# A change to a kernel

A Trainium2 kernel in Tile. Each change is traced through the code before it is run; then its result is given, and at the end why.

## The inputs

From the reference program:

~~~python
D_MODEL = 1024
BATCH = 1
SEQ = 2048
DEPTH = 1
DEC_BATCH = 8
DEC_SEQ = 4
PAST_LEN = 16384
PAGE_SIZE = 128
CHUNK = 128
A_WIDTH = D_MODEL // 2
A_GROUPS = 4
A_GDIM = A_WIDTH // A_GROUPS
POOL_WINDOWS = (2, 4, 8, 16)
B_GROUPS = len(POOL_WINDOWS)
B_WIDTH = D_MODEL // 4
B_GDIM = B_WIDTH // B_GROUPS
POOL_STATE = max(POOL_WINDOWS) - 1
MEM_LEN = 256
C_HEADS = 4
C_WIDTH = D_MODEL // 4
C_HEAD_DIM = C_WIDTH // C_HEADS
N_BRANCH = 3
D_IN = 2 * A_WIDTH + B_WIDTH + C_WIDTH + N_BRANCH * D_MODEL
D_FF = ((8 * D_MODEL // 3) + 127) // 128 * 128
CONV_W = 3
EPS = 1e-6
kernel_name = "hybrid_gmlp_pool_memxattn_decoder_step"
_drawn_inputs = setup_inputs
def setup_inputs(seed: int = 0) -> dict:
    key = jax.random.key(seed)
    ks = jax.random.split(key, 29)
    f32 = jnp.float32
    def nrm(k, shape, scale=1.0):
        return jax.random.normal(k, shape, f32) * scale
    def gain(k, shape):
        return 1.0 + 0.05 * jax.random.normal(k, shape, f32)
    L = DEPTH
    return {
        'x_prompt': nrm(ks[0], (BATCH, SEQ, D_MODEL)),
        'x_sample': nrm(ks[1], (DEC_BATCH, DEC_SEQ, D_MODEL)),
        'mem_prompt': nrm(ks[2], (BATCH, MEM_LEN, D_MODEL)),
        'cache_mem_k': nrm(ks[3], (L, DEC_BATCH, MEM_LEN, C_HEADS, C_HEAD_DIM)),
        'cache_mem_v': nrm(ks[4], (L, DEC_BATCH, MEM_LEN, C_HEADS, C_HEAD_DIM)),
        'state_pool': nrm(ks[5], (L, DEC_BATCH, POOL_STATE, B_WIDTH)),
        'state_conv': nrm(ks[6], (L, DEC_BATCH, CONV_W - 1, D_FF)),
        'norm_mix_pre': gain(ks[7], (L, D_MODEL)),
        'norm_mix_post': gain(ks[8], (L, D_MODEL)),
        'norm_ffn_pre': gain(ks[9], (L, D_MODEL)),
        'norm_ffn_post': gain(ks[10], (L, D_MODEL)),
        'w_in': nrm(ks[11], (L, D_MODEL, D_IN), D_MODEL ** -0.5),
        'b_gate': nrm(ks[12], (L, N_BRANCH * D_MODEL), 0.01),
        'gmlp_ln_g': gain(ks[13], (L, A_WIDTH)),
        'gmlp_ln_b': nrm(ks[14], (L, A_WIDTH), 0.01),
        'w_spatial': nrm(ks[15], (L, A_GROUPS, CHUNK, CHUNK), CHUNK ** -0.5),
        'b_spatial': gain(ks[16], (L, A_GROUPS, CHUNK)),
        'w_pool': nrm(ks[17], (L, B_GROUPS, B_GDIM, B_GDIM), B_GDIM ** -0.5),
        'pool_scale': gain(ks[18], (L, B_WIDTH)),
        'mem_norm': gain(ks[19], (L, D_MODEL)),
        'w_mem_kv': nrm(ks[20], (L, D_MODEL, 2 * C_WIDTH), D_MODEL ** -0.5),
        'w_branch_a': nrm(ks[21], (L, A_WIDTH, D_MODEL), A_WIDTH ** -0.5),
        'w_branch_b': nrm(ks[22], (L, B_WIDTH, D_MODEL), B_WIDTH ** -0.5),
        'w_branch_c': nrm(ks[23], (L, C_WIDTH, D_MODEL), C_WIDTH ** -0.5),
        'w_out': nrm(ks[24], (L, D_MODEL, D_MODEL), D_MODEL ** -0.5),
        'w_up': nrm(ks[25], (L, D_MODEL, 2 * D_FF), D_MODEL ** -0.5),
        'conv_w': nrm(ks[26], (L, CONV_W, D_FF), CONV_W ** -0.5),
        'conv_b': nrm(ks[27], (L, D_FF), 0.01),
        'w_down': nrm(ks[28], (L, D_FF, D_MODEL), D_FF ** -0.5),
    }
def setup_inputs(seed=0):
    import zlib
    import numpy as np
    out = dict(_drawn_inputs(seed))
    spreads = {}
    factors = {'b_gate': 8.0, 'gmlp_ln_b': 6.026, 'conv_b': 8.0}
    for name, (base, spread) in spreads.items():
        noise = np.random.default_rng([zlib.crc32(name.encode()), seed]).standard_normal(out[name].shape)
        drawn = base * np.exp(spread * noise) if base else spread * noise
        out[name] = __import__('jax').numpy.asarray(drawn.astype(out[name].dtype))
    for name, factor in factors.items():
        out[name] = (out[name] * factor).astype(out[name].dtype)
    return out
~~~

## The kernel

This version passes the check below. Parts that the changes do not touch are left out, as marked.

~~~python
from contextlib import ExitStack
from functools import partial
import concourse.bass as bass
import concourse.tile as tile
from concourse import mybir
from concourse.masks import make_identity
from concourse._compat import with_exitstack
F32 = mybir.dt.float32
F32R = mybir.dt.float32r
AF = mybir.ActivationFunctionType
ALU = mybir.AluOpType
AX = mybir.AxisListType
P = 128
D = 1024
SEQ = 2048
NB = 4
TB = 512
NTT = 4
NS = 32
SB = 1
AW = 512
BW = 256
M = 256
DFF = 2816
NF = DFF // P
EPS = 1e-6
PSTATE = 15
NTB = TB + NS
NFM = 2 * P + NS
FSB = 1024
GRP = 2
def subs_of(n):
    k = -(-n // 512)
    step = n // k
    return [(i * step, step) for i in range(k)]
@with_exitstack
def decoder_step(ctx: ExitStack, tc: tile.TileContext, A: dict, O: dict):
    nc = tc.nc
    V, S, G, T, DMA = nc.vector, nc.scalar, nc.gpsimd, nc.tensor, nc.sync
    PS = bass.MemoryType.PSUM
    ctx.enter_context(nc.allow_non_contiguous_dma(reason="weight column blocks"))
    perm = ctx.enter_context(tc.tile_pool(name="perm", bufs=1))
    big = ctx.enter_context(tc.tile_pool(name="big", bufs=6))
    rawp = ctx.enter_context(tc.tile_pool(name="rawp", bufs=2))
    ring = ctx.enter_context(tc.tile_pool(name="ring", bufs=3))
    stat = ctx.enter_context(tc.tile_pool(name="stat", bufs=4))
    w4 = ctx.enter_context(tc.tile_pool(name="w4", bufs=4))
    psm = ctx.enter_context(tc.tile_pool(name="psm", bufs=5, space=PS))
    pst = ctx.enter_context(tc.tile_pool(name="pst", bufs=3, space=PS))
    hdp = ctx.enter_context(tc.tile_pool(name="hdp", bufs=1, space=bass.MemoryType.DRAM))
    def mm():
        return psm.tile([P, 512], F32, name="mm", tag="mm")
    def tp():
        return pst.tile([P, 512], F32, name="tp", tag="tp")
    hd = [hdp.tile([P, D], F32, name=f"hd{i}") for i in range(SEQ // P)]
    hds = hdp.tile([NS, D], F32, name="hds")
    x2 = A["x_prompt"].rearrange("b t d -> (b t) d")
    xs2 = A["x_sample"].rearrange("b t d -> (b t) d")
    w_in = A["w_in"][0].rearrange("(k p) c -> p k c", p=P)
# ... lines 60 to 65 left out
    ident = perm.tile([P, P], F32, name="ident")
    make_identity(nc, ident)
    mhalf = perm.tile([P, 1], F32, name="mhalf")
    G.memset(mhalf, -0.5)
    def load_raw(*parts):
        r = rawp.tile([P, 2048], F32, name="raw", tag="raw")
        o = 0
        views = []
        for ap in parts:
            n = ap.shape[1] * ap.shape[2]
            v = r[:, o:o + n].rearrange("p (a b) -> p a b", a=ap.shape[1])
            DMA.dma_start(v, ap)
            views.append(v)
            o += n
        return r, views
    def split_unit(src):
        a, b = src.shape[1], src.shape[2]
        u = ring.tile([P, 2, 1024], F32R, name="u", tag="u")
        uv = u.rearrange("p s (a b) -> p s a b", a=a)
        S.copy(uv[:, 0], src)
        V.tensor_tensor(uv[:, 1], src, uv[:, 0].bitcast(F32), ALU.subtract)
        return uv
    def pair_units(ap):
        _, (v,) = load_raw(ap)
        return lambda i: split_unit(v[:, :, i * P:(i + 1) * P])
    def xk(halves, k, hl, c0, n):
        per = halves[0].shape[2]
        return halves[k // per][:, hl, k % per, c0:c0 + n]
    def mtile(ps, u, xT, c0, n, ks=range(8)):
        ks = list(ks)
        for i, k in enumerate(ks):
            T.matmul(ps, lhsT=u[:, 0, k], rhs=xk(xT, k, 0, c0, n), start=i == 0, stop=False)
            T.matmul(ps, lhsT=u[:, 0, k], rhs=xk(xT, k, 1, c0, n), start=False, stop=False)
            T.matmul(ps, lhsT=u[:, 1, k], rhs=xk(xT, k, 0, c0, n), start=False, stop=i == len(ks) - 1)
    def tok_mm(ps, lh, ll, wh, wl, first, last):
        T.matmul(ps, lhsT=lh, rhs=wh, start=first, stop=False)
        T.matmul(ps, lhsT=lh, rhs=wl, start=False, stop=False)
        T.matmul(ps, lhsT=ll, rhs=wh, start=False, stop=last)
    def rstd_of(ss, n, scale):
        r = stat.tile([P, 1], F32, name="rs", tag="rs")
        G.tensor_scalar(r[:n], ss, scale, EPS, ALU.mult, ALU.add)
        r2 = stat.tile([P, 1], F32, name="rs2", tag="rs2")
        G.tensor_tensor(r2[:n], r[:n], mhalf[:n], ALU.pow)
        return r2[:n]
    def row_bcast(pool, src, name, tag=None):
        t = pool.tile([P, src.shape[-1]], F32, name=name, tag=tag or name)
        DMA.dma_start(t, src.partition_broadcast(P) if len(src.shape) == 1 else src.broadcast_to([P, src.shape[-1]]))
        return t
    def row_rstd(y, n):
        ss2 = stat.tile([P, 2], F32, name="ss2", tag="ss2")
        for ch in range(2):
            jk = tp()
            S.activation(jk[:n], y[:, ch * 512:(ch + 1) * 512], AF.Square, accum_out=ss2[:n, ch:ch + 1])
        return rstd2(ss2, n)
    def rstd2(ss2, n):
        ss = stat.tile([P, 1], F32, name="ss", tag="ss")
        G.tensor_tensor(ss[:n], ss2[:n, 0:1], ss2[:n, 1:2], ALU.add)
        return rstd_of(ss[:n], n, 1.0 / D)
    def norm_transpose(src, n, grow, dst, c0, loaded=False):
        if loaded:
            xt = src
        else:
            xt = w4.tile([P, D], F32, name="xt", tag="w4")
            DMA.dma_start(xt[:n], src)
        r = row_rstd(xt[:n], n)
        V.scalar_tensor_tensor(xt[:n], xt[:n], r, grow[:n], ALU.mult, ALU.mult)
        per = dst[0].shape[2]
        for q in range(2):
            t = tp()
            for i in range(4):
                k = 4 * q + i
                T.transpose(t[:, i * n:(i + 1) * n], xt[:n, k * P:(k + 1) * P], ident[:n, :n])
            for h in range(4 // per):
                d = dst[(4 * q) // per + h]
                tv = t[:, h * per * n:(h + 1) * per * n].rearrange("p (k c) -> p k c", c=n)
                S.copy(d[:, 0, :, c0:c0 + n], tv)
                V.tensor_tensor(d[:, 1, :, c0:c0 + n], tv, d[:, 0, :, c0:c0 + n].bitcast(F32), ALU.subtract)
    def w3(ps, wh, wl, xh, xl, first, last):
        T.matmul(ps, lhsT=wh, rhs=xh, start=first, stop=False)
        T.matmul(ps, lhsT=wh, rhs=xl, start=False, stop=False)
        T.matmul(ps, lhsT=wl, rhs=xh, start=False, stop=last)
    def back_rows(fm, c0, n):
        rows = w4.tile([P, D], F32, name="rows", tag="w4")
        for q in range(2):
            t = tp()
            for i in range(4):
                T.transpose(t[:n, i * P:(i + 1) * P], fm[:, 4 * q + i, c0:c0 + n], ident)
            S.copy(rows[:n, q * 512:(q + 1) * 512], t[:n])
        return rows
    def finish(y, n, grow, rsrc, dst, eng, rr=None):
        if rr is None:
            rr = w4.tile([P, D], F32, name="rr", tag="w4")
        DMA.dma_start(rr[:n], rsrc)
        r = row_rstd(y, n)
        V.scalar_tensor_tensor(y, y, r, grow[:n], ALU.mult, ALU.mult)
        eng.tensor_tensor(y, y, rr[:n], ALU.add)
        DMA.dma_start(dst, y)
    vecs = perm.tile([P, 114], F32, name="vecs")
    vb = perm.tile([P, 24], F32, name="vb")
    carry = perm.tile([P, 2, NF], F32, name="carry")
    G.memset(carry, 0.0)
    scT = perm.tile([P, 16, NF], F32, name="scT")
    def stage_h(s):
        fpre = row_bcast(w4, A["norm_ffn_pre"], "fpre", tag="w4")
        hT = [big.tile([P, 2, 2, FSB + NS], F32R, name="hT", tag="half") for _ in range(4)]
        for ti in range(FSB // P):
            norm_transpose(hd[s * (FSB // P) + ti], P, fpre, hT, ti * P)
        if s == 1:
            norm_transpose(hds, NS, fpre, hT, FSB)
        return hT
    with ExitStack() as mctx:
        mc = mctx.enter_context(tc.tile_pool(name="mc", bufs=1, reuse_waits="tile"))
        w2 = mctx.enter_context(tc.tile_pool(name="w2", bufs=10, reuse_waits="tile"))
        ep = mctx.enter_context(tc.tile_pool(name="ep", bufs=1, reuse_waits="tile"))
        kT = mc.tile([P, 2, 2, M], F32R, name="kT")
        Vm = mc.tile([P, 2, M], F32, name="Vm")
        def new_half():
            return big.tile([P, 2, 4, NTB], F32R, name="half", tag="half")
        def stage_x(b):
            xT = [new_half(), new_half()]
            for tt in range(NTT):
                r0 = b * TB + tt * P
                norm_transpose(x_first if r0 == 0 else x2[r0:r0 + P], P, pre_row, xT, tt * P, r0 == 0)
            if b == SB:
                norm_transpose(xs2, NS, pre_row, xT, TB)
            return xT
        C = {}
        def stage_consts():
            vl = w4.tile([P, D], F32, name="vl", tag="w4")
            DMA.dma_start(vl[0:24, 0:P], A["b_gate"][0].rearrange("(r p) -> r p", p=P))
            DMA.dma_start(vl[24:90, 0:P], A["conv_w"][0].rearrange("k (f p) -> (k f) p", p=P))
            DMA.dma_start(vl[90:112, 0:P], A["conv_b"][0].rearrange("(r p) -> r p", p=P))
            DMA.dma_start(vl[112:114, 0:P], A["pool_scale"][0].rearrange("(r p) -> r p", p=P))
            t = tp()
            T.transpose(t[:, 0:114], vl[:114, 0:P], ident[:114, :114])
            V.tensor_copy(vecs, t[:, 0:114])
            V.tensor_scalar(vb, t[:, 0:24], 0.5, None, ALU.mult)
            st = A["state_conv"].rearrange("l b j (f p) -> (l b j f) p", p=P)
            sl_ = w4.tile([P, D], F32, name="stc", tag="w4")
            t = tp()
            for i, (r0, rn) in enumerate(((0, 128), (128, 128), (256, 96))):
                DMA.dma_start(sl_[:rn, i * P:(i + 1) * P], st[r0:r0 + rn])
                T.transpose(t[:, r0:r0 + rn], sl_[:rn, i * P:(i + 1) * P], ident[:rn, :rn])
            V.tensor_copy(scT.rearrange("p r f -> p (r f)"), t[:, 0:352])
            lng = row_bcast(mc, A["gmlp_ln_g"], "lng")
            lnb = row_bcast(mc, A["gmlp_ln_b"], "lnb")
            bsp = mc.tile([P, 4, P], F32, name="bsp")
            DMA.dma_start(bsp, A["b_spatial"].rearrange("o g t -> o (g t)").broadcast_to([P, 4 * P]).rearrange("p (g t) -> p g t", g=4))
            wsT = mc.tile([P, 4, P], F32, name="wsT")
            wsn = w4.tile([P, D], F32, name="wsn", tag="w4")
            wv = wsn[:, 0:512].rearrange("p (g s) -> p g s", g=4)
            DMA.dma_start(wv, A["w_spatial"][0].rearrange("g t s -> t g s"))
            G.affine_select(out=wv, in_=wv, compare_op=ALU.is_ge, fill=0.0, base=0,
                            pattern=[[0, 4], [-1, P]], channel_multiplier=1)
            t = tp()
            for g in range(4):
                T.transpose(t[:, g * P:(g + 1) * P], wv[:, g], ident)
            V.tensor_copy(wsT.rearrange("p g t -> p (g t)"), t)
            wbd = mc.tile([NS, 4, NS], F32, name="wbd")
            wbn = w4.tile([P, D], F32, name="wbn", tag="w4")
            wbv = wbn[:NS, 0:4 * NS].rearrange("p (g s) -> p g s", g=4)
            G.memset(wbv, 0.0)
            for b in range(8):
                DMA.dma_start(wbv[4 * b:4 * b + 4, :, 4 * b:4 * b + 4],
                              A["w_spatial"][0][:, 0:4, 0:4].rearrange("g t s -> t g s"))
            G.affine_select(out=wbv, in_=wbv, compare_op=ALU.is_ge, fill=0.0, base=0,
                            pattern=[[0, 4], [-1, NS]], channel_multiplier=1)
            t = tp()
            for g in range(4):
                T.transpose(t[:NS, g * NS:(g + 1) * NS], wbv[:, g], ident[:NS, :NS])
            V.tensor_copy(wbd.rearrange("p g t -> p (g t)"), t[:NS, 0:4 * NS])
            wpb = mc.tile([P, 2, P], F32, name="wpb")
            G.memset(wpb, 0.0)
            for g in range(4):
                r = (g % 2) * 64
                DMA.dma_start(wpb[r:r + 64, g // 2, r:r + 64], A["w_pool"][0, g])
            icnt = mc.tile([P, 2, PSTATE], F32, name="icnt")
            DMA.dma_start(icnt, A["icnt"])
            hal = mc.tile([P, 2, PSTATE], F32, name="hal")
            G.memset(hal, 0.0)
            post_row = row_bcast(mc, A["norm_mix_post"], "post_row")
            C.update(lng=lng, lnb=lnb, bsp=bsp, wsT=wsT, wbd=wbd, wpb=wpb, icnt=icnt, hal=hal, post_row=post_row)
        def stage_mem():
            mrow = row_bcast(w4, A["mem_norm"], "mrow", tag="w4")
            memT = big.tile([P, 8, M], F32, name="memT", tag="half")
            for mt in range(2):
                xn = w4.tile([P, D], F32, name="xt", tag="w4")
# ... lines 253 to 273 left out
            km = w4.tile([P, D], F32, name="km", tag="w4")
# ... lines 275 to 287 left out
        def win3(ap, nb):
            return ap.rearrange("p (b l) -> p b l", b=nb)
        def pool_mean(E, i, nb, L, out, first):
            def w2v():
                s = w2.tile([P, NTB], F32, name="s", tag="w2")
                return win3(s[:, 0:nb * L], nb)
            Tn = L - PSTATE
            s = w2v()
            if i == 0:
                V.tensor_tensor(s[:, :, 13:L], E[:, :, 13:L], E[:, :, 12:L - 1], ALU.add)
                s2 = w2v()
                V.tensor_tensor(s2[64:, :, 15:L], s[64:, :, 15:L], s[64:, :, 13:L - 2], ALU.add)
                lo, hi, wl, wh = s, s2, 2, 4
            else:
                V.tensor_tensor(s[:, :, 1:L], E[:, :, 1:L], E[:, :, 0:L - 1], ALU.add)
                s4 = w2v()
                V.tensor_tensor(s4[:, :, 3:L], s[:, :, 3:L], s[:, :, 1:L - 2], ALU.add)
                s8 = s
                V.tensor_tensor(s8[:, :, 7:L], s4[:, :, 7:L], s4[:, :, 3:L - 4], ALU.add)
                V.tensor_tensor(s4[64:, :, 15:L], s8[64:, :, 15:L], s8[64:, :, 7:L - 8], ALU.add)
                lo, hi, wl, wh = s8, s4, 8, 16
            for (a, z, sw, w) in ((0, 64, lo, wl), (64, P, hi, wh)):
                V.scalar_tensor_tensor(out[a:z], sw[a:z, :, 15:L], 1.0 / w, E[a:z, :, 15:L],
                                       ALU.mult, ALU.subtract)
                if first:
                    V.tensor_tensor(out[a:z, 0, 0:15], sw[a:z, 0, 15:30], C["icnt"][a:z, i], ALU.mult)
                    V.tensor_tensor(out[a:z, 0, 0:15], out[a:z, 0, 0:15], E[a:z, 0, 15:30], ALU.subtract)
        def mixer(b, xT):
            smp = b == SB
            n_all = NTB if smp else TB
            subs = subs_of(n_all)
            tts = [(tt * P, P) for tt in range(NTT)] + ([(TB, NS)] if smp else [])
            psv = [mm() for _ in tts]
            for kh in range(2):
                _, (wr,) = load_raw(w_in[:, 4 * kh:4 * kh + 4, AW:2 * AW])
                for kq in range(2):
                    u = split_unit(wr[:, 2 * kq:2 * kq + 2])
                    for ti, (c0, n) in enumerate(tts):
                        for k in range(2):
                            kk = 4 * kh + 2 * kq + k
                            tok_mm(psv[ti][:n], xk(xT, kk, 0, c0, n), xk(xT, kk, 1, c0, n),
                                   u[:, 0, k], u[:, 1, k], kk == 0, kk == 7)
            if b == 0:
                stage_consts()
            vns = []
            for ti, (c0, n) in enumerate(tts):
                vg = w2.tile([P, NTB], F32, name="vg", tag="w2")
                vv = vg[:n, 0:AW]
                S.activation(vv, psv[ti][:n], AF.Gelu_apprx_tanh)
                bs = stat.tile([P, 6], F32, name="bs", tag="bs")
                V.bn_stats(bs[:n], vv)
                ba = stat.tile([P, 2], F32, name="ba", tag="ba")
                V.bn_aggr(ba[:n], bs[:n])
                r = rstd_of(ba[:n, 1:2], n, 1.0)
                V.scalar_tensor_tensor(vv, vv, ba[:n, 0:1], C["lng"][:n], ALU.subtract, ALU.mult)
                V.scalar_tensor_tensor(vv, vv, r, C["lnb"][:n], ALU.mult, ALU.add)
                vns.append(vg)
                if c0 == TB:
                    DMA.dma_start(O["new_gmlp_v"].rearrange("l b t c -> (l b t) c"), vv)
            brA, brB = new_half(), new_half()
            pu = pair_units(w_in[:, :, 2 * AW:2 * AW + BW])
            pooled = []
            if smp:
                spn = w4.tile([P, D], F32, name="spn", tag="w4")
                DMA.dma_start(spn[:120, 0:BW], A["state_pool"].rearrange("l b s c -> (l b s) c"))
                DMA.dma_start(O["new_pool_sample"][0][:, 0:11], A["state_pool"][0][:, 4:15])
                nps = w4.tile([P, D], F32, name="nps", tag="w4")
            if b == NB - 1:
                npp = w4.tile([P, D], F32, name="npp", tag="w4")
            for i in range(2):
                u = pu(i)
                E = w2.tile([P, NTB], F32, name="E", tag="w2")[:, 0:PSTATE + TB]
                V.tensor_copy(E[:, 0:PSTATE], C["hal"][:, i])
                if smp:
                    Es = ep.tile([P, 8 * 19], F32, name="Es")
# ... lines 363 to 366 left out
                for (c0, n) in subs:
                    ps = mm()
                    mtile(ps[:, :n], u, xT, c0, n)
                    e = min(c0 + n, TB)
                    S.copy(E[:, PSTATE + c0:PSTATE + e], ps[:, 0:e - c0])
                    if smp and e < c0 + n:
                        V.tensor_copy(Es3[:, :, 15:19], win3(ps[:, e - c0:n], 8))
                V.tensor_copy(C["hal"][:, i], E[:, TB:TB + PSTATE])
                po = w2.tile([P, NTB], F32, name="po", tag="w2")
                pool_mean(win3(E, 1), i, 1, PSTATE + TB, win3(po[:, 0:TB], 1), b == 0)
                if smp:
                    pool_mean(Es3, i, 8, 19, win3(po[:, TB:NTB], 8), False)
                    t = tp()
                    sc = w2.tile([P, NTB], F32, name="sc", tag="w2")
# ... lines 381 to 400 left out
            qq = big.tile([P, 2, 2, NTB], F32R, name="qq", tag="half")
            qT = []
            if smp:
                sw = big.tile([P, 4352], F32, name="sw", tag="half")
# ... lines 405 to 424 left out
            for ti in range(NTT):
# ... lines 426 to 433 left out
                nm = stat.tile([P, 2, 2], F32, name="nm", tag="nm")
                sm = stat.tile([P, 4], F32, name="sm", tag="sm")
                pr = w4.tile([P, 4, M], F32, name="pr", tag="w4")
# ... lines 437 to 445 left out
                pT = w4.tile([P, 4, 2, P], F32, name="pT", tag="w4")
# ... lines 447 to 465 left out
            for gp in range(2):
                pu = pair_units(w_in[:, :, gp * 256:gp * 256 + 256])
                for gi in range(2):
                    g = 2 * gp + gi
                    u = pu(gi)
                    ug = w2.tile([P, NTB], F32, name="ug", tag="w2")
# ... lines 472 to 479 left out
                    av = w2.tile([P, NTB], F32, name="av", tag="w2")
# ... lines 481 to 496 left out
            for jp in range(4):
                c = slice(jp * 256, jp * 256 + 256)
                gates = {}
                for i in range(3):
                    pu = pair_units(w_in[:, :, 1536 + i * D + jp * 256:1536 + i * D + jp * 256 + 256])
                    for jj in range(2):
                        j = 2 * jp + jj
                        u = pu(jj)
                        gt = w2.tile([P, NTB], F32, name="gt", tag="w2")
                        for (c0, n) in subs:
                            ps = mm()
                            mtile(ps[:, :n], u, xT, c0, n)
                            S.activation(gt[:, c0:c0 + n], ps[:, :n], AF.Tanh,
                                         bias=vb[:, i * 8 + j:i * 8 + j + 1], scale=0.5)
                        gates[i, jj] = gt
                r, _ = load_raw(w_a[:, :, c], w_b[:, :, c], w_c[:, :, c])
                rv = r.rearrange("p (k c) -> p k c", k=8)
                for jj in range(2):
# ... lines 515 to 517 left out
                    for (c0, n) in subs:
                        for gt, ks in ((g0, range(4)), (g1, range(4, 6)), (g2, range(6, 8))):
                            ps = mm()
                            mtile(ps[:, :n], u, [brA, brB], c0, n, ks)
                            V.scalar_tensor_tensor(gt[:, c0:c0 + n], gt[:, c0:c0 + n], 1.0, ps[:, :n],
                                                   ALU.add, ALU.mult)
                    V.tensor_tensor(g0[:, 0:n_all], g0[:, 0:n_all], g1[:, 0:n_all], ALU.add)
                    V.tensor_tensor(g0[:, 0:n_all], g0[:, 0:n_all], g2[:, 0:n_all], ALU.add)
                    hi = mg[j // 4][:, 0, j % 4, 0:n_all]
                    S.activation(hi, g0[:, 0:n_all], AF.Copy, scale=0.5)
                    V.scalar_tensor_tensor(mg[j // 4][:, 1, j % 4, 0:n_all], g0[:, 0:n_all], 0.5,
                                           hi.bitcast(F32), ALU.mult, ALU.subtract)
            return mg
        def outproj(b, mg):
            smp = b == SB
            nt = NTT - 2 if smp else NTT
            if b < NB - 1:
                mix = big.tile([P, 4352], F32, name="mix", tag="half")
                mixv = [[mix[:, ti * D + ch * 512:ti * D + (ch + 1) * 512] for ti in range(nt)] for ch in range(2)]
            else:
                mixv = [[w2.tile([P, NTB], F32, name="mixh", tag="w2")[:, 0:512] for _ in range(nt)] for _ in range(2)]
            if smp:
                mixF = mix[:, 2 * D:2 * D + 8 * NFM].rearrange("p (m c) -> p m c", m=8)
            ss2 = [stat.tile([P, 2], F32, name="ss2", tag="ss2") for _ in range(nt)]
            for ch in range(2):
                pso = [mm() for _ in range(nt)]
                if smp:
                    psf = [mm(), mm(), mm(), tp()]
                for kh in range(2):
                    _, (wr,) = load_raw(w_out[:, 4 * kh:4 * kh + 4, ch * 512:(ch + 1) * 512])
                    for kq in range(2):
                        u = split_unit(wr[:, 2 * kq:2 * kq + 2])
                        for k in range(2):
                            kk = 4 * kh + 2 * kq + k
                            for ti in range(nt):
                                tok_mm(pso[ti], xk(mg, kk, 0, ti * P, P), xk(mg, kk, 1, ti * P, P),
                                       u[:, 0, k], u[:, 1, k], kk == 0, kk == 7)
                            if smp:
                                for m in range(4):
                                    w3(psf[m][:, 0:NFM], u[:, 0, k, m * P:(m + 1) * P], u[:, 1, k, m * P:(m + 1) * P],
                                       xk(mg, kk, 0, 2 * P, NFM), xk(mg, kk, 1, 2 * P, NFM), kk == 0, kk == 7)
                for ti in range(nt):
                    S.activation(mixv[ch][ti], pso[ti], AF.Square, accum_out=ss2[ti][:, ch:ch + 1])
                    S.copy(mixv[ch][ti], pso[ti])
                if smp:
                    for m in range(4):
                        (V.tensor_copy if m % 2 else S.copy)(mixF[:, 4 * ch + m], psf[m][:, 0:NFM])
            for ti in range(nt):
                xr = w4.tile([P, D], F32, name="xr", tag="w4")
                DMA.dma_start(xr, x2[b * TB + ti * P:b * TB + (ti + 1) * P])
                r = rstd2(ss2[ti], P)
                for ch in range(2):
                    m_, cs = mixv[ch][ti], slice(ch * 512, (ch + 1) * 512)
                    V.scalar_tensor_tensor(m_, m_, r, C["post_row"][:, cs], ALU.mult, ALU.mult)
                    V.tensor_tensor(m_, m_, xr[:, cs], ALU.add)
                    DMA.dma_start(hd[b * NTT + ti][:, cs], m_)
            if smp:
                for g, n in ((0, P), (1, P), (2, NS)):
                    r0 = b * TB + (2 + g) * P
                    mS = back_rows(mixF, g * P, n)
                    finish(mS[:n], n, C["post_row"], x2[r0:r0 + P] if n == P else xs2,
                           hd[b * NTT + 2 + g] if n == P else hds, V)
        def sample_attn(sw, brB):
            ck = A["cache_mem_k"][0].rearrange("b (a p) h d -> b p a (h d)", p=P)
# ... lines 582 to 597 left out
            nm = stat.tile([P, 1], F32, name="nm1", tag="nm1")
            sm = stat.tile([P, 1], F32, name="sm1", tag="sm1")
            V.tensor_reduce(nm, sc[:, 0:M], AX.X, ALU.max, negate=True)
            S.activation(pr, sc[:, 0:M], AF.Exp, bias=nm, accum_out=sm)
            V.reciprocal(sm, sm)
            V.tensor_scalar(pr, pr, sm, None, ALU.mult)
            t = tp()
            for mt in range(2):
# ... lines 606 to 617 left out
            for hp in range(2):
                for hh in range(2):
                    sl = slice(64 * hh, 64 * hh + 64)
                    hi = win3(brB[sl, 0, 2 + hp, TB:NTB], 8)
                    lo = win3(brB[sl, 1, 2 + hp, TB:NTB], 8)
                    S.copy(hi, aov[sl, :, hp, hh])
                    V.tensor_tensor(lo, aov[sl, :, hp, hh], hi.bitcast(F32), ALU.subtract)
        x_first = w4.tile([P, D], F32, name="xt", tag="w4")
        DMA.dma_start(x_first, x2[0:P])
        pre_row = row_bcast(mc, A["norm_mix_pre"], "pre_row")
        xT_next = stage_x(0)
        for b in range(NB):
            xT = xT_next
            mg = mixer(b, xT)
            if b + 1 < NB:
                xT_next = stage_x(b + 1)
            else:
                hT0 = stage_h(0)
            outproj(b, mg)
    with ExitStack() as fctx:
        fc = fctx.enter_context(tc.tile_pool(name="fc", bufs=1, reuse_waits="tile"))
        ap_ = fctx.enter_context(tc.tile_pool(name="ap", bufs=6, reuse_waits="tile"))
        cp = fctx.enter_context(tc.tile_pool(name="cp", bufs=1, reuse_waits="tile"))
        fpost = row_bcast(fc, A["norm_ffn_post"], "fpost")
        def cw(k, f):
            return vecs[:, 24 + k * NF + f:25 + k * NF + f]
        def conv_out():
            cf = scT.rearrange("p r f -> p (r f)")
            o2 = O["new_conv_sample"].rearrange("l b j (f p) -> (l b j f) p", p=P)
            t = tp()
            ob = w4.tile([P, D], F32, name="ob", tag="w4")
            for i, (r0, rn) in enumerate(((0, 128), (128, 128), (256, 96))):
                T.transpose(t[:rn, i * P:(i + 1) * P], cf[:, r0:r0 + rn], ident)
                V.tensor_copy(ob[:rn, i * P:(i + 1) * P], t[:rn, i * P:(i + 1) * P])
                DMA.dma_start(o2[r0:r0 + rn], ob[:rn, i * P:(i + 1) * P])
            T.transpose(t[:2 * NF, 3 * P:4 * P], carry.rearrange("p j f -> p (j f)"), ident)
            V.tensor_copy(ob[:2 * NF, 3 * P:4 * P], t[:2 * NF, 3 * P:4 * P])
            DMA.dma_start(O["new_conv_prompt"].rearrange("l b j (f p) -> (l b j f) p", p=P),
                          ob[:2 * NF, 3 * P:4 * P])
        def ffn(s, hT, pending):
            smp = s == 1
            n_all = FSB + NS if smp else FSB
            subs = subs_of(n_all)
            ntt = FSB // P
            tts = [(i * P, P) for i in range(ntt)] + ([(FSB, NS)] if smp else [])
            Yb = [big.tile([P, 4352], F32, name="Y", tag="half") for _ in range(2)]
            nt = ntt - 2 if smp else ntt
            Y = [Yb[ti // 4][:, (ti % 4) * D:(ti % 4 + 1) * D] for ti in range(nt)]
            if smp:
                Yf = Yb[1][:, 2 * D:2 * D + 8 * NFM].rearrange("p (m c) -> p m c", m=8)
            ng = NF // GRP
            def up(gidx):
                c = gidx * GRP * P
                gu = pair_units(w_up[:, :, c:c + 256])
                uu = pair_units(w_up[:, :, DFF + c:DFF + c + 256])
                acts = []
                for jj in range(GRP):
                    f = gidx * GRP + jj
                    gE = cp.tile([P, 2 + FSB], F32, name="gE", tag="gE")
                    V.tensor_copy(gE[:, 0:2], carry[:, :, f])
                    if smp:
                        gS = cp.tile([P, 8, 6], F32, name="gS", tag="gS")
                        V.tensor_copy(gS[:, :, 0:2], scT[:, :, f].rearrange("p (b j) -> p b j", j=2))
                    u = gu(jj)
                    for (c0, n) in subs:
                        ps = mm()
                        mtile(ps[:, :n], u, hT, c0, n)
                        e = min(c0 + n, FSB)
                        S.copy(gE[:, 2 + c0:2 + e], ps[:, 0:e - c0])
                        if e < c0 + n:
                            S.copy(gS[:, :, 2:6], win3(ps[:, e - c0:n], 8))
                    V.tensor_copy(carry[:, :, f], gE[:, FSB:FSB + 2])
                    d = cp.tile([P, FSB + NS], F32, name="d", tag="d", bufs=2)
                    V.tensor_scalar(d[:, 0:FSB], gE[:, 0:FSB], cw(0, f), None, ALU.mult)
                    for k in (1, 2):
                        V.scalar_tensor_tensor(d[:, 0:FSB], gE[:, k:k + FSB], cw(k, f), d[:, 0:FSB], ALU.mult, ALU.add)
                    if smp:
                        ds = win3(d[:, FSB:FSB + NS], 8)
                        V.tensor_copy(scT[:, :, f].rearrange("p (b j) -> p b j", j=2), gS[:, :, 4:6])
                        V.tensor_scalar(ds, gS[:, :, 0:4], cw(0, f), None, ALU.mult)
                        for k in (1, 2):
                            V.scalar_tensor_tensor(ds, gS[:, :, k:k + 4], cw(k, f), ds, ALU.mult, ALU.add)
                    S.activation(d[:, 0:n_all], d[:, 0:n_all], AF.Gelu_apprx_tanh, bias=vecs[:, 90 + f:91 + f])
                    u = uu(jj)
                    for (c0, n) in subs:
                        ps = mm()
                        mtile(ps[:, :n], u, hT, c0, n)
                        V.tensor_tensor(d[:, c0:c0 + n], d[:, c0:c0 + n], ps[:, :n], ALU.mult)
                    ah = ap_.tile([P, FSB + NS], F32R, name="ah", tag="a")
                    al = ap_.tile([P, FSB + NS], F32R, name="al", tag="a")
                    S.copy(ah[:, 0:n_all], d[:, 0:n_all])
                    V.tensor_tensor(al[:, 0:n_all], d[:, 0:n_all], ah[:, 0:n_all].bitcast(F32), ALU.subtract)
                    acts.append((ah, al))
                return acts
            def down(gidx, acts):
                _, (wr,) = load_raw(w_down[:, gidx * GRP:(gidx + 1) * GRP])
                us = [split_unit(wr[:, j:j + 1]) for j in range(GRP)]
                def put(yd, ps):
                    if gidx == 0:
                        S.copy(yd, ps)
                    else:
                        V.tensor_tensor(yd, yd, ps, ALU.add)
                last = gidx == ng - 1
                if smp:
                    for m in range(8):
                        ps = mm()
                        for j in range(GRP):
                            ah, al = acts[j]
                            mc_ = slice(m * P, (m + 1) * P)
                            w3(ps[:, 0:NFM], us[j][:, 0, 0, mc_], us[j][:, 1, 0, mc_],
                               ah[:, nt * P:n_all], al[:, nt * P:n_all], j == 0, j == GRP - 1)
                        put(Yf[:, m], ps[:, 0:NFM])
                    if last:
                        for g, n in ((0, P), (1, P), (2, NS)):
                            r0 = s * FSB + (nt + g) * P
                            yr = back_rows(Yf, g * P, n)
                            finish(yr[:n], n, fpost, hd[s * ntt + nt + g] if n == P else hds,
                                   O["y_prompt"][0, r0:r0 + P] if n == P else O["y_sample"].rearrange("b t d -> (b t) d"), G)
                for ti in range(nt):
                    for ch in range(2):
                        ps = mm()
                        cc = slice(ch * 512, (ch + 1) * 512)
                        for j in range(GRP):
                            ah, al = acts[j]
                            tok_mm(ps, ah[:, ti * P:(ti + 1) * P], al[:, ti * P:(ti + 1) * P],
                                   us[j][:, 0, 0, cc], us[j][:, 1, 0, cc], j == 0, j == GRP - 1)
                        put(Y[ti][:, cc], ps)
                    if last:
                        r0 = s * FSB + ti * P
                        fin = partial(finish, Y[ti], P, fpost, hd[s * ntt + ti], O["y_prompt"][0, r0:r0 + P],
                                      G if smp and ti < 3 else V,
                                      ap_.tile([P, FSB + NS], F32, name="rra", tag="a")[:, 0:D] if smp and ti in (4, 5) else None)
                        if s + 1 < SEQ // FSB:
                            later.append(fin)
                        else:
                            fin()
            later = []
            prev = up(0)
            for fin in pending:
                fin()
            for gidx in range(1, ng):
                cur = up(gidx)
                if gidx == ng - 1:
                    hT_next = stage_h(s + 1) if s + 1 < SEQ // FSB else None
                    if smp:
                        conv_out()
                down(gidx - 1, prev)
                prev = cur
            down(ng - 1, prev)
            return hT_next, later
        hT, pending = hT0, []
        for s in range(SEQ // FSB):
            hT, pending = ffn(s, hT, pending)
_INS = ["x_prompt", "x_sample", "mem_prompt", "cache_mem_k", "cache_mem_v", "state_pool", "state_conv",
        "norm_mix_pre", "norm_mix_post", "norm_ffn_pre", "norm_ffn_post", "w_in", "b_gate", "gmlp_ln_g",
        "gmlp_ln_b", "w_spatial", "b_spatial", "w_pool", "pool_scale", "mem_norm", "w_mem_kv", "w_branch_a",
        "w_branch_b", "w_branch_c", "w_out", "w_up", "conv_w", "conv_b", "w_down"]
_OUTS = [("y_prompt", (1, 2048, 1024)), ("y_sample", (8, 4, 1024)), ("new_mem_k", (1, 1, 256, 4, 64)),
# ... lines 776 to 778 left out
def kernel(**inputs):
    import numpy as _np
    import concourse.bacc as _bacc
    from concourse.bass_utils import run_bass_kernel_spmd as _run
    nc = _bacc.Bacc("TRN2", target_bir_lowering=False, num_devices=1)
    arrays, ins, outs = {}, {}, {}
    for name in _INS:
        a = _np.ascontiguousarray(inputs[name])
        arrays[f"in_{name}"] = a
        ins[name] = nc.dram_tensor(f"in_{name}", a.shape, mybir.dt.from_np(a.dtype), kind="ExternalInput").ap()
# ... lines 789 to 793 left out
    ins["icnt"] = nc.dram_tensor("icnt", icnt.shape, F32, kind="ExternalInput").ap()
    for name, shape in _OUTS:
        outs[name] = nc.dram_tensor(f"out_{name}", shape, F32, kind="ExternalOutput").ap()
# ... lines 797 to 801 left out
~~~

## The check

Each version is built for the chip and then run in the instruction-level simulator with its race detector on. The run must end, and the outputs must be finite and agree with the reference within bounds. A version can fail by a data race, a semaphore race, a deadlock, NaN or inf, wrong values, a read of memory that it has not written, or a refusal by the build. The simulator fills memory that was never written with NaN and refuses most reads of bytes that still belong to an earlier tile. Tile gives a tile its slot at its first write; tiles of one tag take their slots in the order in which the code first writes them, while other ready work may be reordered; a deadlock over slots is found when the kernel is built. The race detector takes semaphore waits and drains, with what follows from them, as order. Queue order serves between TensorE's matmuls and transposes, except in the row-tile case below; on another engine it does not order a compute instruction's write after an earlier compute instruction's read, whatever the distance. It also counts as data races, when nothing orders them, two engines on one PSUM bank and 32-partition quadrant, reads included; two matmuls from different row tiles of one tiling mode into one bank and quadrant; and two Pool instructions in which different Q7 cores both read or both write the same 16 partitions, the cores being counted from each operand's start partition. A wait on an engine's compute instruction covers its earlier compute instructions. Most reads of SBUF or PSUM bytes last written under another tensor's name are refused, padding included.

## Change 1, to the kernel above

~~~diff
--- before.py
+++ after.py
@@ -101,9 +101,9 @@
         T.matmul(ps, lhsT=lh, rhs=wh, start=first, stop=False)
         T.matmul(ps, lhsT=lh, rhs=wl, start=False, stop=False)
         T.matmul(ps, lhsT=ll, rhs=wh, start=False, stop=last)
-    def rstd_of(ss, n, scale):
+    def rstd_of(ms, n, more=0.0):
         r = stat.tile([P, 1], F32, name="rs", tag="rs")
-        G.tensor_scalar(r[:n], ss, scale, EPS, ALU.mult, ALU.add)
+        G.tensor_scalar(r[:n], ms, more, EPS, ALU.add, ALU.add)
         r2 = stat.tile([P, 1], F32, name="rs2", tag="rs2")
         G.tensor_tensor(r2[:n], r[:n], mhalf[:n], ALU.pow)
         return r2[:n]
@@ -115,20 +115,20 @@
         ss2 = stat.tile([P, 2], F32, name="ss2", tag="ss2")
         for ch in range(2):
             jk = tp()
-            S.activation(jk[:n], y[:, ch * 512:(ch + 1) * 512], AF.Square, accum_out=ss2[:n, ch:ch + 1])
+            S.activation(jk[:n], y[:, ch * 512:(ch + 1) * 512], AF.Square, scale=D ** -0.5,
+                         accum_out=ss2[:n, ch:ch + 1])
         return rstd2(ss2, n)
     def rstd2(ss2, n):
-        ss = stat.tile([P, 1], F32, name="ss", tag="ss")
-        G.tensor_tensor(ss[:n], ss2[:n, 0:1], ss2[:n, 1:2], ALU.add)
-        return rstd_of(ss[:n], n, 1.0 / D)
-    def norm_transpose(src, n, grow, dst, c0, loaded=False):
-        if loaded:
-            xt = src
-        else:
+        return rstd_of(ss2[:n, 0:1], n, ss2[:n, 1:2])
+    def norm_rows(src, n, grow, loaded=None):
+        xt = loaded
+        if xt is None:
             xt = w4.tile([P, D], F32, name="xt", tag="w4")
             DMA.dma_start(xt[:n], src)
         r = row_rstd(xt[:n], n)
         V.scalar_tensor_tensor(xt[:n], xt[:n], r, grow[:n], ALU.mult, ALU.mult)
+        return xt
+    def to_features(xt, n, dst, c0):
         per = dst[0].shape[2]
         for q in range(2):
             t = tp()
@@ -140,6 +140,19 @@
                 tv = t[:, h * per * n:(h + 1) * per * n].rearrange("p (k c) -> p k c", c=n)
                 S.copy(d[:, 0, :, c0:c0 + n], tv)
                 V.tensor_tensor(d[:, 1, :, c0:c0 + n], tv, d[:, 0, :, c0:c0 + n].bitcast(F32), ALU.subtract)
+    def norm_steps(items, grow, dst, ahead):
+        q = []
+        for src, n, c0, loaded in items:
+            q.append((norm_rows(src, n, grow, loaded), n, c0))
+            if len(q) > ahead:
+                xt, n_, c_ = q.pop(0)
+                to_features(xt, n_, dst, c_)
+                yield
+            elif len(q) == ahead:
+                yield
+        for xt, n_, c_ in q:
+            to_features(xt, n_, dst, c_)
+            yield
     def w3(ps, wh, wl, xh, xl, first, last):
         T.matmul(ps, lhsT=wh, rhs=xh, start=first, stop=False)
         T.matmul(ps, lhsT=wh, rhs=xl, start=False, stop=False)
@@ -168,11 +181,10 @@
     def stage_h(s):
         fpre = row_bcast(w4, A["norm_ffn_pre"], "fpre", tag="w4")
         hT = [big.tile([P, 2, 2, FSB + NS], F32R, name="hT", tag="half") for _ in range(4)]
-        for ti in range(FSB // P):
-            norm_transpose(hd[s * (FSB // P) + ti], P, fpre, hT, ti * P)
+        items = [(hd[s * (FSB // P) + ti], P, ti * P, None) for ti in range(FSB // P)]
         if s == 1:
-            norm_transpose(hds, NS, fpre, hT, FSB)
-        return hT
+            items.append((hds, NS, FSB, None))
+        return hT, norm_steps(items, fpre, hT, 2)
     with ExitStack() as mctx:
         mc = mctx.enter_context(tc.tile_pool(name="mc", bufs=1, reuse_waits="tile"))
         w2 = mctx.enter_context(tc.tile_pool(name="w2", bufs=10, reuse_waits="tile"))
@@ -183,12 +195,11 @@
             return big.tile([P, 2, 4, NTB], F32R, name="half", tag="half")
         def stage_x(b):
             xT = [new_half(), new_half()]
-            for tt in range(NTT):
-                r0 = b * TB + tt * P
-                norm_transpose(x_first if r0 == 0 else x2[r0:r0 + P], P, pre_row, xT, tt * P, r0 == 0)
+            items = [(x2[b * TB + tt * P:b * TB + (tt + 1) * P], P, tt * P, x_first if b + tt == 0 else None)
+                     for tt in range(NTT)]
             if b == SB:
-                norm_transpose(xs2, NS, pre_row, xT, TB)
-            return xT
+                items.append((xs2, NS, TB, None))
+            return xT, norm_steps(items, pre_row, xT, 2 if b else 0)
         C = {}
         def stage_consts():
             vl = w4.tile([P, D], F32, name="vl", tag="w4")
@@ -319,7 +330,7 @@
             tts = [(tt * P, P) for tt in range(NTT)] + ([(TB, NS)] if smp else [])
             psv = [mm() for _ in tts]
             for kh in range(2):
-                _, (wr,) = load_raw(w_in[:, 4 * kh:4 * kh + 4, AW:2 * AW])
+                _, (wr,) = v_first if b + kh == 0 else load_raw(w_in[:, 4 * kh:4 * kh + 4, AW:2 * AW])
                 for kq in range(2):
                     u = split_unit(wr[:, 2 * kq:2 * kq + 2])
                     for ti, (c0, n) in enumerate(tts):
@@ -338,7 +349,7 @@
                 V.bn_stats(bs[:n], vv)
                 ba = stat.tile([P, 2], F32, name="ba", tag="ba")
                 V.bn_aggr(ba[:n], bs[:n])
-                r = rstd_of(ba[:n, 1:2], n, 1.0)
+                r = rstd_of(ba[:n, 1:2], n)
                 V.scalar_tensor_tensor(vv, vv, ba[:n, 0:1], C["lng"][:n], ALU.subtract, ALU.mult)
                 V.scalar_tensor_tensor(vv, vv, r, C["lnb"][:n], ALU.mult, ALU.add)
                 vns.append(vg)
@@ -528,7 +539,7 @@
                     V.scalar_tensor_tensor(mg[j // 4][:, 1, j % 4, 0:n_all], g0[:, 0:n_all], 0.5,
                                            hi.bitcast(F32), ALU.mult, ALU.subtract)
             return mg
-        def outproj(b, mg):
+        def outproj(b, mg, steps):
             smp = b == SB
             nt = NTT - 2 if smp else NTT
             if b < NB - 1:
@@ -538,8 +549,11 @@
                 mixv = [[w2.tile([P, NTB], F32, name="mixh", tag="w2")[:, 0:512] for _ in range(nt)] for _ in range(2)]
             if smp:
                 mixF = mix[:, 2 * D:2 * D + 8 * NFM].rearrange("p (m c) -> p m c", m=8)
-            ss2 = [stat.tile([P, 2], F32, name="ss2", tag="ss2") for _ in range(nt)]
+            ss2 = [stat.tile([P, 2], F32, name="sso", tag="sso") for _ in range(nt)]
             for ch in range(2):
+                if smp:
+                    for _ in range(4):
+                        next(steps, None)
                 pso = [mm() for _ in range(nt)]
                 if smp:
                     psf = [mm(), mm(), mm(), tp()]
@@ -556,12 +570,17 @@
                                 for m in range(4):
                                     w3(psf[m][:, 0:NFM], u[:, 0, k, m * P:(m + 1) * P], u[:, 1, k, m * P:(m + 1) * P],
                                        xk(mg, kk, 0, 2 * P, NFM), xk(mg, kk, 1, 2 * P, NFM), kk == 0, kk == 7)
+                        if not smp:
+                            next(steps, None)
                 for ti in range(nt):
-                    S.activation(mixv[ch][ti], pso[ti], AF.Square, accum_out=ss2[ti][:, ch:ch + 1])
+                    S.activation(mixv[ch][ti], pso[ti], AF.Square, scale=D ** -0.5,
+                                 accum_out=ss2[ti][:, ch:ch + 1])
                     S.copy(mixv[ch][ti], pso[ti])
                 if smp:
                     for m in range(4):
                         (V.tensor_copy if m % 2 else S.copy)(mixF[:, 4 * ch + m], psf[m][:, 0:NFM])
+            for _ in steps:
+                pass
             for ti in range(nt):
                 xr = w4.tile([P, D], F32, name="xr", tag="w4")
                 DMA.dma_start(xr, x2[b * TB + ti * P:b * TB + (ti + 1) * P])
@@ -625,15 +644,18 @@
         x_first = w4.tile([P, D], F32, name="xt", tag="w4")
         DMA.dma_start(x_first, x2[0:P])
         pre_row = row_bcast(mc, A["norm_mix_pre"], "pre_row")
-        xT_next = stage_x(0)
+        v_first = load_raw(w_in[:, 0:4, AW:2 * AW])
+        xT_next, steps = stage_x(0)
+        for _ in steps:
+            pass
         for b in range(NB):
             xT = xT_next
             mg = mixer(b, xT)
             if b + 1 < NB:
-                xT_next = stage_x(b + 1)
+                xT_next, steps = stage_x(b + 1)
             else:
-                hT0 = stage_h(0)
-            outproj(b, mg)
+                hT0, steps = stage_h(0)
+            outproj(b, mg, steps)
     with ExitStack() as fctx:
         fc = fctx.enter_context(tc.tile_pool(name="fc", bufs=1, reuse_waits="tile"))
         ap_ = fctx.enter_context(tc.tile_pool(name="ap", bufs=6, reuse_waits="tile"))
@@ -709,7 +731,7 @@
                     V.tensor_tensor(al[:, 0:n_all], d[:, 0:n_all], ah[:, 0:n_all].bitcast(F32), ALU.subtract)
                     acts.append((ah, al))
                 return acts
-            def down(gidx, acts):
+            def down(gidx, acts, steps):
                 _, (wr,) = load_raw(w_down[:, gidx * GRP:(gidx + 1) * GRP])
                 us = [split_unit(wr[:, j:j + 1]) for j in range(GRP)]
                 def put(yd, ps):
@@ -742,6 +764,7 @@
                             tok_mm(ps, ah[:, ti * P:(ti + 1) * P], al[:, ti * P:(ti + 1) * P],
                                    us[j][:, 0, 0, cc], us[j][:, 1, 0, cc], j == 0, j == GRP - 1)
                         put(Y[ti][:, cc], ps)
+                    next(steps, None)
                     if last:
                         r0 = s * FSB + ti * P
                         fin = partial(finish, Y[ti], P, fpost, hd[s * ntt + ti], O["y_prompt"][0, r0:r0 + P],
@@ -751,19 +774,22 @@
                             later.append(fin)
                         else:
                             fin()
-            later = []
+            later, hT_next, steps = [], None, iter(())
             prev = up(0)
             for fin in pending:
                 fin()
             for gidx in range(1, ng):
                 cur = up(gidx)
                 if gidx == ng - 1:
-                    hT_next = stage_h(s + 1) if s + 1 < SEQ // FSB else None
+                    if s + 1 < SEQ // FSB:
+                        hT_next, steps = stage_h(s + 1)
                     if smp:
                         conv_out()
-                down(gidx - 1, prev)
+                down(gidx - 1, prev, steps)
                 prev = cur
-            down(ng - 1, prev)
+            down(ng - 1, prev, steps)
+            for _ in steps:
+                pass
             return hT_next, later
         hT, pending = hT0, []
         for s in range(SEQ // FSB):
~~~

### Trace

1. The hunks in order.
 - `rstd_of(ms, n, more=0.0)`: the Pool op becomes add, add. Tags "rs" and "rs2" stay.
 - `row_rstd`: Square gets `scale=D ** -0.5`. `rstd2` drops tag "ss" and passes `ss2[:n, 1:2]` as a scalar operand.
 - `norm_transpose` becomes `norm_rows` (w4), `to_features` (tp, dst) and the generator `norm_steps`.
 - `stage_h` and `stage_x` return (tiles, generator).
 - `mixer`: `v_first` replaces the first raw load, and the `rstd_of` call changes.
 - `outproj(b, mg, steps)`: "sso" tag, `next` calls, scaled Square, a drain before `xr`.
 - Main loop: `v_first` is loaded before `stage_x(0)`, and the steps are passed on.
 - `down(gidx, acts, steps)`, and a drain at the end of `ffn`.

2. Arithmetic. D ** -0.5 is 1/32, exactly 0.03125. ScalarE computes `func(scale * in + bias)`, as the Trainium skill says in "ScalarE: Activation LUTs", so each half accumulates sum(x²)/1024. The Pool op gives (ms0 + ms1) + EPS, where the old one gave (ss0 + ss1)/1024 + EPS. These are equal up to rounding. For the layer norm, `rstd_of(ba[:n, 1:2], n)` gives var + 0.0 + EPS, where the old form was var·1.0 + EPS. Values hold.

3. Is the new Pool operand legal? `more` is a [n, 1] fp32 column of an SBUF stat tile, and the second scalar is the immediate EPS. Every operand starts at partition 0, so core k handles the same partitions for each, and nothing touches PSUM. Both columns of `ss2` are written by the two `accum_out` activations under the same tile, in `row_rstd` as in `outproj`. The Trainium skill describes [P, 1] scalars for the Vector engine and does not say it for this Pool op, which leaves a small doubt. The ordinary form of a per-partition scalar beside an immediate is what the line uses.

4. Is any caller left on an old signature? The printed users of `norm_transpose` were `stage_h` and `stage_x`, both rewritten. `finish` calls `row_rstd(y, n)`, unchanged. `stage_mem` is partly left out; it makes its own `xn`, and its hidden lines are not judged. `ffn` receives `hT0`, which is unpacked from the pair.

5. Generator, ahead = 0 (`stage_x(0)`). Item 0 has `x_first` as loaded. The queue length is 1 > 0, so it is popped, `to_features` runs, and it yields. This happens four times and the `for _ in steps` loop exhausts it. It is the old order. `x_first` is given only where `b + tt == 0`.

6. Generator, ahead = 2, four items (`stage_x(2)` or `stage_x(3)`). Item 0: length 1, no yield. Item 1: length 2, yield. Item 2: length 3, pop item 0, features, yield. Item 3: pop item 1, yield. The tail does items 2 and 3 with two yields, five in all. Five items (`stage_x(1)`, with xs2 at c0 = 512) give six. Eight items (`stage_h(0)`) give nine and nine items (`stage_h(1)`) give ten. Every item reaches `to_features` once, with its own n and c0.

7. Is each generator finished before its dst is read? In `outproj`, a non-sample block offers 2·2·2 = 8 `next` calls, then `for _ in steps` drains the ninth. The sample block offers 4 before ch 0 and 4 before ch 1. The next `mixer` starts after the drain. In `ffn(0)`, `down(9)` gives 8 and `down(10)` gives 8 more, and the final loop closes it. `hT` is whole before `ffn(1)` reads it.

8. Does w4, with four slots, deadlock? In `stage_h`, fpre takes one slot at its DMA, and the queue holds xt0, xt1, xt2 at its peak: 1 + 3 = 4. Before xt3 is first written, `to_features(xt0)` has been issued; its eight transposes free the slot and wait on nothing later in w4. Middle trip: xt5 waits for xt2's transposes, already issued. Last trip: the tail issues only features. Does any other w4 tile fall between? In `outproj`, `xr`, `rows` and `rr` come after the drain. In `down` for s = 0, `finish` is only appended to `later`, and `conv_out` belongs to smp. For s = 1, steps is `iter(())`. The pending finishes run after `up(0)` of the next `ffn`, when fpre is released. The count is exactly full and never exceeded.

9. The "half" slots, six. In `outproj(b)` for b < 3: mg 2, new xT 2, mix 1, five in all. First writes: xT at the second `next`, mix after the ch 0 matmuls. The old xT, brA, brB and qq had their last reads in `mixer`. In `outproj(3)`: mg 2 plus hT 4 is 6, and mixh sits in w2. In `ffn(0)`: the new hT is first written inside `down(9)`, after `up(10)` issued the last reads of the old hT; with Yb 2 the total is 6. In `ffn(1)`, the new Yb is first written in `down(0)`, after the pending finishes. No waiting cycle appears.

10. PSUM. Block 1 holds pso 2 and psf 3 in mm, five of five, and psf[3] in tp. Its slot comes at its first matmul, after the four `next` calls. At ch 1 the fifth yield and the end of the generator are reached before new matmuls. Copies of ch 0's psf[3] are issued by then, and two other tp slots serve in any case. Other blocks hold pso 4 and nothing in tp, so jk and t rotate through three. In `down`, mm tiles close before each `next`.

11. Can an interleaved transpose clear bits of an open accumulation? The Trainium skill, in "PSUM — Partial Sum Buffer", limits clearing to the written bank and its quadrants. Each mm and tp tile is a full 2 KiB bank, so t never shares a bank with pso. The 32-row transposes of the sample rows also land only in their own t, all from row position 0.

12. Stat tags. Would the held sums of `outproj` block `row_rstd`? With one "ss2" tag, four held tiles would take every slot while `steps` needs more. The new tag "sso" has its own four slots, for nt ≤ 4, released by `rstd2`. The dropped "ss" tag had tiles half as wide, so growth is a few bytes at most.

13. Raw ring. `v_first` takes one of two raw slots, 4·512 = 2048 elements, and is read by `split_unit` in `mixer(0)` at kh = 0. kh = 1 takes the second slot. `stage_x` loads no raw tile. `_, (wr,) = v_first if ... else ...` unpacks the returned pair either way.

14. DRAM reads. `stage_h(0)` reads hd[0..7], written by `outproj(0)` and `outproj(1)`, including hd[6], hd[7] through `finish`. `stage_h(1)` reads hd[8..15] and hds, all written before the ffn. The lazy generator only moves those reads later, so no unwritten bytes are met.

15. Weighing. No fault remains on the printed lines. The riskiest new access is the fourth w4 tile of `stage_h`, with fpre and three rows live; `xt, n_, c_ = q.pop(0)` followed by `to_features` before the next `norm_rows` closes it. Residual doubts are the Pool scalar operand and the hidden lines. The forecast is a pass.

Verdict before the run: it passes the check (chance of passing: 87 in 100).

### Result

The version passed the check.

## Why change 1 passed

A near version deadlocked:

~~~text
DeadlockException: Deadlock detected!
Tile xt_10458 (needed by I-10459, InstDMACopy from kernel.py::127) is waiting for a slot of tag 'w4' of pool 'w4' (bufs=4); all of that tag's slots are held by fpre_10112, xt_10273, xt_10330, xt_10401.
Tile ss2_10403 (needed by I-10405, InstActivation from kernel.py::118) is waiting for a slot of tag 'ss2' (without tag= or offset=, a tile's tag is its name) of pool 'stat' (bufs=4); all of that tag's slots are held by ss2_10126, ss2_10127, ss2_10128, ss2_10129.
[cut]
~~~

From that version to this one:

~~~diff
--- before.py
+++ after.py
@@ -550,5 +550,5 @@
             if smp:
                 mixF = mix[:, 2 * D:2 * D + 8 * NFM].rearrange("p (m c) -> p m c", m=8)
-            ss2 = [stat.tile([P, 2], F32, name="ss2", tag="ss2") for _ in range(nt)]
+            ss2 = [stat.tile([P, 2], F32, name="sso", tag="sso") for _ in range(nt)]
             for ch in range(2):
                 if smp:
~~~

The change lets `norm_steps` run inside `outproj`, between the accumulations into `ss2[ti][:, ch:ch + 1]` and the later `rstd2(ss2[ti], P)`. For blocks 0, 2 and 3, `nt` is 4. Those four tiles are first written after ch 0's matmuls and stay live until after `for _ in steps`. Every `norm_rows` calls `row_rstd`, which needs a stat slot of tag "ss2". In blocks 0 and 2 the four `next` calls of ch 0 already take in every row; in block 3 they take in five of eight, so three rows are still to be normed while the sums are held.

With the held tiles on "ss2" too, all four slots of that tag in `stat` are taken. The near version's message shows this: `ss2_10403` waits while ss2_10126 to ss2_10129 hold the tag. That blocked Square is likely the norm of a held row, so that row's w4 slot is never freed, and `xt_10458` waits behind fpre and three xt tiles. The presence of fpre places this in the last `outproj`, with `stage_h(0)`'s steps.

The line `name="sso", tag="sso"` gives the held sums four slots of their own, so `row_rstd` rotates freely. The w4 tag is then exactly full, fpre plus three rows, and `q.pop(0)` followed by `to_features` issues the transposes that free the oldest row before the next one is loaded. The rule, that one tag shares `bufs` slots and that a cycle over them is found at build, comes from the message and the stated check.

On a chip. No chip run of this version is shown, and a pass in the simulator leaves that open.

The trace in hindsight. The forecast was right. Step 12 decided it: it names the four held sums and the separate tag; step 8 closes w4. Step 9 says "Yb 2 the total is 6" for `ffn(0)` as the new hT comes in, which is right because the old hT is finished. Its "xT at the second `next`", said of b < 3, is right too: with `ahead` 2 the second `next` resumes to item 2 and pops item 0, in blocks 0, 1 and 2 alike. Step 10 says "Other blocks hold pso 4 and nothing in tp", which is correct. The pass settles the doubt of step 3 for the build and simulator only.

To carry over. When a change interleaves a helper with code that holds tiles across it, count, per tag, the tiles held plus the most that the helper has live at once before any held one is released.
